# A change to a kernel

A Trainium2 kernel in raw Bass. Each change is traced through the code before it is run; then its result is given, and at the end why.

## The inputs

From the reference program:

~~~python
D_MODEL = 1024
BATCH = 1
SEQ = 512
DEPTH = 1
DEC_BATCH = 1
DEC_SEQ = 64
PAST_LEN = 128
CHUNK = 64
GLA_HEADS = 4
GLA_DK = D_MODEL // (2 * GLA_HEADS)
GLA_DV = D_MODEL // GLA_HEADS
GLA_RANK = 16
GLA_GATE_TAU = 16.0
DSA_HEADS = 8
DSA_KV_HEADS = 2
DSA_HEAD_DIM = 64
IDX_HEADS = 4
IDX_DIM = 64
IDX_SCALE = (IDX_HEADS * IDX_DIM) ** -0.5
TOPK_MAX = 256
QUERY_BLOCK = 128
FFN_DIM = 2816
CONV_W = 3
EPS = 1e-6
IN_SIZES = (GLA_HEADS * GLA_DK, GLA_HEADS * GLA_DK, GLA_HEADS * GLA_DV, GLA_RANK, GLA_HEADS * GLA_DV,
            DSA_HEADS * DSA_HEAD_DIM, DSA_KV_HEADS * DSA_HEAD_DIM, DSA_KV_HEADS * DSA_HEAD_DIM,
            IDX_HEADS * IDX_DIM, IDX_DIM, IDX_HEADS, 2 * D_MODEL)
D_IN = sum(IN_SIZES)
kernel_name = 'gla_dsa_convffn_stream_step'
_drawn_inputs = setup_inputs
def setup_inputs(seed: int = 0) -> dict:
    key = jax.random.key(seed)
    ks = jax.random.split(key, 24)
    nrm = jax.random.normal
    f32 = jnp.float32
    G, hd = DSA_KV_HEADS, DSA_HEAD_DIM
    def gain(k, n):
        return 1.0 + 0.02 * nrm(k, (DEPTH, n), f32)
    return {
        'x_prompt': nrm(ks[0], (BATCH, SEQ, D_MODEL), f32),
        'x_sample': nrm(ks[1], (DEC_BATCH, DEC_SEQ, D_MODEL), f32),
        'cache_k': nrm(ks[2], (DEPTH, DEC_BATCH, PAST_LEN, G, hd), f32),
        'cache_v': nrm(ks[3], (DEPTH, DEC_BATCH, PAST_LEN, G, hd), f32),
        'cache_k_idx': nrm(ks[4], (DEPTH, DEC_BATCH, PAST_LEN, IDX_DIM), f32),
        'state_gla': nrm(ks[5], (DEPTH, DEC_BATCH, GLA_HEADS, GLA_DK, GLA_DV), f32),
        'state_ffn_conv': nrm(ks[6], (DEPTH, DEC_BATCH, CONV_W - 1, 2 * FFN_DIM), f32),
        'attn_pre_norm': gain(ks[7], D_MODEL),
        'w_in': nrm(ks[8], (DEPTH, D_MODEL, D_IN), f32) * D_MODEL ** -0.5,
        'w_gla_gate_up': nrm(ks[9], (DEPTH, GLA_RANK, GLA_HEADS * GLA_DK), f32) * GLA_RANK ** -0.5,
        'b_gla_gate': 0.1 * nrm(ks[10], (DEPTH, GLA_HEADS * GLA_DK), f32),
        'gla_head_norm': gain(ks[11], GLA_DV),
        'w_branch_gla': nrm(ks[12], (DEPTH, GLA_HEADS * GLA_DV, D_MODEL), f32) * (GLA_HEADS * GLA_DV) ** -0.5,
        'w_branch_dsa': nrm(ks[13], (DEPTH, DSA_HEADS * hd, D_MODEL), f32) * (DSA_HEADS * hd) ** -0.5,
        'w_out': nrm(ks[14], (DEPTH, D_MODEL, D_MODEL), f32) * D_MODEL ** -0.5,
        'attn_post_norm': gain(ks[15], D_MODEL),
        'ffn_pre_norm': gain(ks[16], D_MODEL),
        'w_up': nrm(ks[17], (DEPTH, D_MODEL, 2 * FFN_DIM), f32) * D_MODEL ** -0.5,
        'conv_w': nrm(ks[18], (DEPTH, CONV_W, 2 * FFN_DIM), f32) * CONV_W ** -0.5,
        'conv_b': 0.02 * nrm(ks[19], (DEPTH, 2 * FFN_DIM), f32),
        'w_down': nrm(ks[20], (DEPTH, FFN_DIM, D_MODEL), f32) * FFN_DIM ** -0.5,
        'ffn_post_norm': gain(ks[21], D_MODEL),
    }
def setup_inputs(seed=0):
    import zlib
    import numpy as np
    out = dict(_drawn_inputs(seed))
    spreads = {}
    factors = {'gla_head_norm': 3.579,
     'attn_post_norm': 3.464,
     'ffn_pre_norm': 2.861,
     'conv_b': 3.493,
     'ffn_post_norm': 4.74}
    for name, (base, spread) in spreads.items():
        noise = np.random.default_rng([zlib.crc32(name.encode()), seed]).standard_normal(out[name].shape)
        drawn = base * np.exp(spread * noise) if base else spread * noise
        out[name] = __import__('jax').numpy.asarray(drawn.astype(out[name].dtype))
    for name, factor in factors.items():
        out[name] = (out[name] * factor).astype(out[name].dtype)
    return out
~~~

## The kernel

This version passes the check below. Parts that the changes do not touch are left out, as marked.

~~~python
from contextlib import ExitStack
import concourse.bass as bass
from concourse import mybir
F32 = mybir.dt.float32
F32R = mybir.dt.float32r
U32 = mybir.dt.uint32
ACT = mybir.ActivationFunctionType
ALU = mybir.AluOpType
P = 128
D = 1024
KD = D // P
SEQ = 512
DEC = 64
PAST = 128
T = DEC + SEQ
HALF = T // 2
CHUNK = 64
GH, DK, DV = 4, 128, 256
RANK = 16
TAU = 16.0
QH, KVH, HD = 8, 2, 64
# ... lines 22 to 32 left out
TILES = 5
# ... lines 34 to 120 left out
GLA_STEPS = [(s, t) for t in range(TILES) for s in "ab"]
# ... lines 122 to 124 left out
AT_GLA = ATT_SLOTS[-1] + 1
AT_NORM = AT_GLA + len(GLA_STEPS) + 2
def plan_aux():
    aux = {}
    def put(s, op):
        aux.setdefault(s, []).append(op)
    put(2, ("keyt", 0))
    put(AT_IDX - 1, ("isplit", 0))
    for i in range(len(IDX_TILES)):
        if i + 1 < len(IDX_TILES):
            put(AT_IDX + i, ("isplit", i + 1))
        put(AT_IDX + i, ("idx", i))
    put(ATT_SLOTS[NATT] + 1, ("past", 0))
    put(AT_ATT - 1, ("qsplit", 0))
    for n, s in enumerate(ATT_SLOTS):
        put(s, ("att", n))
    for i in range(len(GLA_STEPS)):
        put(AT_GLA + i + (i > 0), ("gla", i))
    put(0, ("coef", 0))
# ... lines 144 to 152 stand in the diff
    while n < len(rounds):
        if SLOTS[s - 1].kind != "z":
            room += 1000 if s < AT_IDX + len(IDX_TILES) else 1600 if s < AT_ATT else ATT_ROOM
        while n < len(rounds) and AT_IDX + rounds[n][0] < s and room > 0:
            put(s, ("topk", rounds[n:n + 1]))
            room -= 2 * width(IDX_TILES[rounds[n][0]]) + 220
# ... lines 159 to 163 left out
    for n, s_ in enumerate(SLOTS):
        if s_.kind == "z":
            put(n, ("soft", s_.i))
            put(n + 1, ("scan", s_.i))
            put(n + 2, ("decay", s_.i))
            put(n + 3, ("apply", s_.i))
# ... lines 170 to 175 left out
OUT_PLAN = [("split", OUT0 + 1), ("split", OUT0 + 2), ("evac", 1, 0), ("evac", 1, 1), ("evac", 1, 2), ("split", OUT0 + 3),
            ("evac", 3, 0), ("residual", 0), ("evac", 3, 1), ("residual", 1), ("norm", 0), ("evac", 3, 2), ("residual", 2),
            ("norm", 1), ("split", OUT0 + 4), ("turned", 0), ("split", OUT0 + 5), ("norm", 2), ("evac", 5, 0), ("evac", 5, 1),
# ... lines 179 to 182 left out
def layer_kernel(nc, A, O):
# ... lines 184 to 186 left out
    with ExitStack() as ctx:
        base = (nc.sbuf_base + 63) // 64 * 64
        def at(name, shape, dtype, offset):
            size = 4
            for d in shape[1:]:
                size *= d
            assert base + offset + size <= nc.sbuf_usable_end, name
            return nc.alloc_sbuf_tensor_at(name, shape, dtype, offset=base + offset)
        def sem(name):
            return ctx.enter_context(nc.semaphore(name))
        ps = ctx.enter_context(nc.psum_tensor("ps", [P, 8, 512], F32))
# ... lines 198 to 204 left out
        ones = at("ones", [P, P], F32, o + 512)
        cmask = at("cmask", [P, GH, P], F32, o + 1024)
        restart = at("restart", [P, T], F32, o + 3072)
        cols = at("cols", [P, 288], F32, o + 5376)
        small = at("small", [P, 128], F32, o + 6528)
        ebl = at("ebl", [P, GH, NCH], F32, o + 7040)
# ... lines 211 to 215 left out
        ghi = at("ghi", [P, KD, T], F32R, o)
        qk = at("qk", [P, 2 * GH, T], F32, o + 20480)
        gq, gk, got = qk[:, 0:GH, :], qk[:, GH:2 * GH, :], qk
        gates_in = at("gates_in", [P, 4, T], F32, o + 20480)
        gpost = at("gpost", [P, D], F32, o + 20480 + 9216)
        gffn = at("gffn", [P, D], F32, o + 20480 + 9216 + 4096)
        o1 = o + 38912
        izr = at("izr", [P, 2, PAST + T], F32R, o1)
        iqt = at("iqt", [P, 2, T], F32, o1 + 5632)
        krem = at("krem", [P, GH, T], F32, o1)
        k_hi = at("k_hi", [P, KVH, PAST + T], F32R, o1 + 10240)
        k_idx = at("k_idx", [P, TILES, 256], F32, o1 + 15872)
# ... lines 228 to 235 stand in the diff
        o2 = o1 + 29856
        aqt = at("aqt", [P, 4, T], F32, o2)
# ... lines 238 to 243 stand in the diff
        o3 = o2 + 28928
        score = [at(f"score{i}", [P, width(tt)], F32, o3 + off)
                 for i, (tt, off) in enumerate(zip(IDX_TILES, (0, 768, 1792, 3328)))]
        bias0 = at("bias0", [P, P], F32, o3 + 5376)
        lg = at("lg", [P, 3, 512], F32, o3 + 5888)
        pt = at("pt", [P, 2, 512], F32, o3 + 12032)
# ... lines 250 to 252 left out
        scm = at("scm", [P, GH, P], F32, o3)
        krem_t = at("krem_t", [P, GH, P], F32, o3 + 2048)
        k_left = at("k_left", [P, GH, P], F32, o3 + 4096)
        k_cross = at("k_cross", [P, GH, P], F32, o3 + 6144)
        q_tile = at("q_tile", [P, GH, P], F32, o3 + 8192)
        dlo = at("dlo", [P, 4, T], F32R, o3)
        silu_in = at("silu_in", [P, 2, T], F32, o3 + 10240)
# ... lines 260 to 278 left out
        wsq, wsum, wfirst, eps = small[:, 56:66], small[:, 68:73], small[:, 76:81], small[:, 84:85]
        table_probe = small[:, 88:89]
        ebl_tile = small[:, 96:96 + GH * TILES].rearrange("p (h t) -> p h t", h=GH)
        col_gate, col_hn = cols[:, 88:92], cols[:, 92:94]
        cw0, cw1, cw2, cbias = cols[:, 0:44], cols[:, 44:88], cols[:, 96:140], cols[:, 140:184]
        cstate = cols[:, 184:272]
        x_loaded = [sem(f"x_loaded{tt}") for tt in range(TILES)]
        gpre_loaded, coefs_loaded, cache_loaded = sem("gpre_loaded"), sem("coefs_loaded"), sem("cache_loaded")
        wgu_loaded, past_loaded = sem("wgu_loaded"), sem("past_loaded")
        raw_loaded = [sem("raw_loaded0"), sem("raw_loaded1")]
        hi_ready, lo_ready, panel_used = sem("hi_ready"), sem("lo_ready"), sem("panel_used")
        act_chain, dve_chain, pool_chain = sem("act_chain"), sem("dve_chain"), sem("pool_chain")
        consts_ready = sem("consts_ready")
        coefs_turned, coefs_ready = sem("coefs_turned"), sem("coefs_ready")
        stats_primed = sem("stats_primed")
        sumsq_ready, root_ready, xn_ready = sem("sumsq_ready"), sem("root_ready"), sem("xn_ready")
        x_turned, xhi_ready, xlo_ready = sem("x_turned"), sem("xhi_ready"), sem("xlo_ready")
        kv_done, kv_copied, keys_turned, keys_ready = sem("kv_done"), sem("kv_copied"), sem("keys_turned"), sem("keys_ready")
        keys_hi, q_hi_ready, q_ready = sem("keys_hi"), sem("q_hi_ready"), sem("q_ready")
        unit_done, unit_free = sem("unit_done"), [sem("unit_free0"), sem("unit_free1")]
        tanh_ready, stage_saved = sem("tanh_ready"), [sem("stage_saved0"), sem("stage_saved1")]
        dots_done, relu_ready, scored = sem("dots_done"), sem("relu_ready"), sem("scored")
        logits_done, masked, probs_ready = sem("logits_done"), sem("masked"), sem("probs_ready")
        probs_turned, pt_ready, pv_done, o_scaled = sem("probs_turned"), sem("pt_ready"), sem("pv_done"), sem("o_scaled")
        o_turned, o_ready = sem("o_turned"), sem("o_ready")
        soft_ready, diff_ready = sem("soft_ready"), sem("diff_ready")
        decay_exp, decay_used = sem("decay_exp"), sem("decay_used")
        gla_a, gla_b = sem("gla_scores_done"), sem("gla_tile_done")
# ... lines 307 to 314 stand in the diff
        merged, mhi_ready, mlo_ready = sem("merged"), sem("mhi_ready"), sem("mlo_ready")
        posts_loaded, x_reloaded = sem("posts_loaded"), sem("x_reloaded")
        wide_done, wide_squared, wide_free, first_half, yroot_ready, x1_ready = (
            sem("wide_done"), sem("wide_squared"), sem("wide_free"), sem("first_half"), sem("yroot_ready"), sem("x1_ready"))
        x1_sq, xroot_ready, xn2_ready = sem("x1_sq"), sem("xroot_ready"), sem("xn2_ready")
        x2_turned, x2hi_ready, x2lo_ready, x1_saved = sem("x2_turned"), sem("x2hi_ready"), sem("x2lo_ready"), sem("x1_saved")
        h_ready, rim_ready, taps_done, ca_ready, gelu_ready, u_ready, uhi_ready, ulo_ready, tails_saved = (
            sem("h_ready"), sem("rim_ready"), sem("taps_done"), sem("ca_ready"), sem("gelu_ready"), sem("u_ready"), sem("uhi_ready"), sem("ulo_ready"), sem("tails_saved"))
        tails_turned, tails_ready, gfin_loaded = sem("tails_turned"), sem("tails_ready"), sem("gfin_loaded")
        x1_loaded = [sem(f"x1_loaded{b}") for b in range(4)]
        tables_in, sample_low, sample_summed = sem("tables_in"), sem("sample_low"), sem("sample_summed")
        out_ready, stored, y_stored = sem("out_ready"), sem("stored"), sem("y_stored")
        w_in, w_up, w_down = A["w_in"][0], A["w_up"][0], A["w_down"][0]
# ... lines 328 to 396 left out
        def _(sp):
            def load_x(tt):
                src = A["x_sample"][0] if tt == 0 else A["x_prompt"][0, P * (tt - 1):P * tt, :]
                sp.dma_start(x_tok[0:rows(tt), tt, :], src).then_inc(x_loaded[tt], 16)
            def load(p):
                if p >= 2:
                    sp.wait_ge(lo_ready, p - 1)
                for d, s in panel_loads(p):
                    sp.dma_start(d, s).then_inc(raw_loaded[p % 2], 16)
            load_x(0)
            sp.dma_start(gpre[:, :], A["attn_pre_norm"][0].partition_broadcast(P)).then_inc(gpre_loaded, 16)
            load_x(1)
            for p in range(UP0 + 2):
                load(p)
                if p == 0:
                    for tt in range(2, TILES):
                        load_x(tt)
                if p == 1:
                    ck, cv = A["cache_k"][0, 0], A["cache_v"][0, 0]
                    sp.dma_start(cache[:, 0, :], ck.rearrange("s g d -> s (g d)")).then_inc(cache_loaded, 16)
# ... lines 417 to 424 stand in the diff
                    sp.wait_ge(lo_ready, UP0 + j - 1)
                    for d, s in up_loads(j, up_slot(r)):
                        sp.dma_start(d, s).then_inc(raw_loaded[up_slot(r)], 16)
            for p in range(DOWN0, NP):
                load(p)
            sp.wait_ge(x1_saved, 16 * TILES)
            sp.wait_ge(h_ready, 2 * KF)
            for tt in range(TILES):
                if tt == 2:
                    sp.wait_ge(ulo_ready, KF)
                    sp.wait_ge(tails_saved, 4 * KF)
                if tt == TILES - 1:
                    sp.wait_ge(out_ready, 1)
                sp.dma_start(x1_back[tt % 4][0:rows(tt), :], x1_dram[tt, 0:rows(tt)]).then_inc(x1_loaded[tt % 4], 16)
            for tt in range(TILES - 2):
                store_result(sp, tt)
            store_result(sp, TILES - 2)
            store_result(sp, TILES - 1)
            sp.wait_ge(y_stored, 16 * TILES)
            sp.wait_ge(stored, 16 * (8 + 2))
        @block.gpsimd
        def _(pool):
# ... lines 447 to 451 left out
            cwt = A["conv_w"][0].rearrange("j (b p) -> j b p", p=P)
            cst = A["state_ffn_conv"][0, 0].rearrange("j (b p) -> j b p", p=P)
# ... lines 454 to 457 left out
            for r, n, t, src in ((0, nb, 0, cwt[0]), (nb, nb, 0, cwt[1]),
                                 (2 * nb, 4, 0, A["b_gla_gate"][0].rearrange("(b p) -> b p", p=P)),
                                 (2 * nb + 4, 2, 0, A["gla_head_norm"].rearrange("l (b p) -> (l b) p", p=P)),
                                 (0, nb, 1, cwt[2]), (nb, nb, 1, A["conv_b"][0].rearrange("(b p) -> b p", p=P)),
                                 (0, nb, 2, cst[0]), (nb, nb, 2, cst[1])):
                pool.dma_start(coef_rows[r:r + n, t, :], src).then_inc(coefs_loaded, 16)
            nc.gpsimd.memset(ones[:, :], 1.0).then_inc(consts_ready, 1)
            link(nc.gpsimd.memset(cmask[:, :, :], 1.0))
            nc.gpsimd.affine_select(out=cmask[:, :, :], in_=cmask[:, :, :], compare_op=ALU.is_ge, fill=0.0, base=0,
# ... lines 467 to 474 stand in the diff
            pool.wait_ge(kv_copied, TILES)
            kp, vp, ip = (O[n][0, 0].rearrange("(t p) g d -> p t (g d)", p=P) if n != "kidx_p" else
                          O[n][0, 0].rearrange("(t p) d -> p t d", p=P) for n in ("k_p", "v_p", "kidx_p"))
            pool.dma_start(kp, k_idx[:, 1:TILES, 0:128]).then_inc(stored, 16)
            pool.dma_start(ip, k_idx[:, 1:TILES, 128:192]).then_inc(stored, 16)
            pool.dma_start(O["k_s"][0, 0].rearrange("s g d -> s (g d)"), k_idx[0:DEC, 0, 0:128]).then_inc(stored, 16)
# ... lines 481 to 484 left out
            for s, slot in enumerate(SLOTS):
# ... lines 486 to 490 left out
                for op, n in AUX.get(s, []):
                    if op == "past":
                        pool.wait_ge(logits_done, NATT)
                        pool.dma_start(state[:, 0, :, :], A["state_gla"][0, 0].rearrange("h d v -> d h v")).then_inc(past_loaded, 16)
                        nc.gpsimd.memset(state[:, 1, :, :], 0.0).then_inc(pads_zero, 1)
                    if op == "gla":
                        step, tt = GLA_STEPS[n]
                        if n == 0:
                            pool.wait_ge(o_ready, len(ATT_TILES))
                            nc.gpsimd.memset(scm[:, :, :], 0.0).then_inc(pads_zero, 1)
                            nc.gpsimd.memset(krem_t[:, :, :], 0.0).then_inc(pads_zero, 1)
                            pool.wait_ge(decay_used, 3 * GH)
                        elif step == "a":
# ... lines 504 to 506 left out
                            nc.gpsimd.tensor_tensor(q_tile[:, :, CHUNK:P], gq[:, :, b:b + CHUNK],
                                                    ebl[:, :, 2 * tt - 1:2 * tt].to_broadcast([P, GH, CHUNK]), ALU.mult).then_inc(q_scaled, 1)
                        if step == "b" and tt + 1 < TILES:
# ... lines 510 to 512 left out
                            nc.gpsimd.tensor_tensor(k_left[:, :, 0:CHUNK], krem[:, :, a:b],
                                                    ebl[:, :, 2 * tt + 2:2 * tt + 3].to_broadcast([P, GH, CHUNK]), ALU.mult).then_inc(k_scaled, 1)
# ... lines 515 to 517 left out
                    if op == "square":
# ... lines 519 to 522 left out
                        else:
                            pool.wait_ge(head_out, n)
# ... lines 525 to 531 left out
            pool.wait_ge(glo_ready, GH)
            for q in range(KD):
# ... lines 534 to 539 left out
                if q == 0:
                    pool.dma_start(gpost[:, :], A["attn_post_norm"][0].partition_broadcast(P)).then_inc(posts_loaded, 16)
                    pool.dma_start(gffn[:, :], A["ffn_pre_norm"][0].partition_broadcast(P)).then_inc(posts_loaded, 16)
# ... lines 543 to 551 left out
            for i in range(2):
                for h in (ha, hb):
                    nc.gpsimd.memset(h[:, i, 2 + DEC:4 + DEC], 0.0).then_inc(pads_zero, 1)
# ... lines 555 to 571 left out
            pool.dma_start(gfin[:, :], A["ffn_post_norm"][0].partition_broadcast(P)).then_inc(gfin_loaded, 16)
# ... lines 573 to 576 left out
        def _(act):
# ... lines 578 to 582 left out
            def split(p):
# ... lines 584 to 589 left out
                nc.scalar.activation(whi[:, p % 2, 0:n], raw[:, p % 2, 0:n], ACT.Copy).then_inc(hi_ready, 1)
# ... lines 591 to 596 left out
            def square(tt):
# ... lines 598 to 601 left out
            def root(tt):
                nc.scalar.activation(rstd[:, tt:tt + 1], ssq[:, tt:tt + 1], ACT.Sqrt, scale=1.0 / D, bias=eps).then_inc(root_ready, 1)
            def turned(tt):
                for kh in range(2):
# ... lines 606 to 608 left out
                    nc.scalar.activation(xhi[:, 4 * kh:4 * kh + 4, tok(tt).start:tok(tt).start + n],
                                         ps[:, 5 + t % 3, :].rearrange("p (k c) -> p k c", k=4)[:, :, 0:n], ACT.Copy).then_inc(xhi_ready, 1)
# ... lines 611 to 621 left out
            for tt in range(TILES):
# ... lines 623 to 625 left out
                nc.scalar.activation(v_low[:, tt, :], ps[:, tt, 192:340], ACT.Copy).then_inc(kv_copied, 1)
            def copy_unit(slot):
# ... lines 628 to 632 left out
                if slot.kind == "aq":
                    nc.scalar.activation(feat(aqt[:, i, :]), src, ACT.Copy).then_inc(free, 1)
                elif slot.kind == "iq":
                    nc.scalar.activation(feat(iqt[:, i, :]), src, ACT.Copy).then_inc(free, 1)
                elif slot.kind == "gq":
                    nc.scalar.activation(feat(gq[:, i, :]), src, ACT.Copy, scale=DK ** -0.5).then_inc(free, 1)
                elif slot.kind == "gk":
                    nc.scalar.activation(feat(gk[:, i, :]), src, ACT.Copy).then_inc(free, 1)
                elif slot.kind == "gv":
                    t0 = slot.part // 2 * 2
                    n = slot.part - t0 + 1
                    nc.scalar.activation(v_tok[:, t0:t0 + n, 256 * i:256 * i + 256], ps[:, pair:pair + n, 0:256],
                                         ACT.Copy).then_inc(free, 1)
                elif slot.kind == "z":
                    if i >= 1:
                        act.wait_ge(decay_used, 3 * i)
                    nc.scalar.activation(feat(tmp[:, 0, :]), src, ACT.Identity, bias=col_gate[:, i:i + 1]).then_inc(free, 1)
                else:
# ... lines 651 to 653 left out
                    nc.scalar.activation(feat(stage[:, n % 2, :]), src, ACT.Tanh, scale=0.5)\
                        .then_inc(tanh_ready if slot.kind == "gr" else free, 1)
            def query_hi(t, g):
                tt = ATT_TILES[t]
                k = rows(tt)
                c = slice(tok(tt).start, tok(tt).start + k)
# ... lines 660 to 665 left out
                half = slice(64 * g, 64 * g + 64)
                nc.scalar.activation(q_split[half, 4 * g:4 * g + 4, 0:k], aqt[half, :, c], ACT.Copy).then_inc(q_hi_ready, 1)
            def aux(op, n):
                if op == "coef":
                    act.wait_ge(coefs_turned, 1)
                    nc.scalar.activation(cols[:, 0:94], ps[:, 7, 0:94], ACT.Copy)
                    nc.scalar.activation(cols[:, 96:272], ps[:, 7, 96:272], ACT.Copy).then_inc(coefs_ready, 1)
                elif op == "keyt":
                    act.wait_ge(keys_turned, 1)
# ... lines 675 to 682 stand in the diff
                            nc.scalar.activation(k_hi[half, g, PAST + DEC:], ps[r, 5, :], ACT.Copy)
                            ins = nc.scalar.activation(k_hi[half, g, 0:PAST + DEC], ps[r, 7, 0:PAST + DEC], ACT.Copy)
                    ins.then_inc(keys_hi, 1)
                elif op == "isplit":
                    c = tok(IDX_TILES[n])
                    if n == 0:
# ... lines 689 to 695 left out
                    nc.scalar.activation(q_split[0:64, f:f + IH:2, :], iqt[0:64, :, c], ACT.Copy)
                    nc.scalar.activation(q_split[64:128, f + 1:f + IH:2, :], iqt[64:128, :, c], ACT.Copy).then_inc(q_hi_ready, 1)
# ... lines 698 to 707 left out
                elif op == "att":
# ... lines 709 to 720 left out
                    if n < NATT:
                        w = width(ATT_TILES[n // QH])
                        act.wait_ge(masked, n + 1)
                        nc.scalar.activation(lg[:, n % 3, 0:w], lg[:, n % 3, 0:w], ACT.Exp, bias=negmax[:, n % 3:n % 3 + 1],
                                             scale=-1.0, accum_out=rowsum[:, n % 4:n % 4 + 1]).then_inc(probs_ready, 1)
# ... lines 726 to 728 left out
                    if m >= 0 and m % QH == QH - 1:
# ... lines 730 to 733 left out
                        nc.scalar.activation(aqt[:, :, tok(tt).start:tok(tt).start + k],
                                             ps[:, 4 + (n + 1) % 2, :].rearrange("p (b c) -> p b c", b=4)[:, :, 0:k], ACT.Copy).then_inc(o_ready, 1)
# ... lines 736 to 741 left out
                elif op == "decay":
                    z, a, b = tmp[:, 0, :], tmp[:, 1, :], tmp[:, 2, :]
                    act.wait_ge(diff_ready, n + 1)
                    nc.scalar.activation(b, b, ACT.Exp, scale=1.0 / TAU).then_inc(decay_exp, 1)
                    nc.scalar.activation(z, a, ACT.Exp, scale=1.0 / TAU).then_inc(decay_exp, 1)
                    link(nc.scalar.activation(ebl[:, n, :], a.rearrange("p (n c) -> p n c", c=CHUNK)[:, :, CHUNK - 1],
                                              ACT.Exp, scale=1.0 / TAU))
                    act.wait_ge(decay_exp, 3 * n + 2)
                    nc.scalar.activation(a, a, ACT.Exp, scale=-1.0 / TAU).then_inc(decay_exp, 1)
                elif op == "gla":
                    step, tt = GLA_STEPS[n]
                    if step == "a":
                        act.wait_ge(gla_a, tt + 1)
                        act.wait_ge(pads_zero, 6)
                        k = rows(tt)
                        nc.scalar.activation(krem_t[0:k, :, :], ps[0:k, 4, :].rearrange("p (h d) -> p h d", h=GH), ACT.Copy)\
                            .then_inc(krem_ready, 1)
                    else:
                        act.wait_ge(gla_b, tt + 1)
                        k = rows(tt)
                        nc.scalar.activation(got[:, :, tok(tt).start:tok(tt).start + k],
                                             ps[:, 6:8, :].rearrange("p a (b c) -> p (a b) c", b=4)[:, :, 0:k], ACT.Copy)\
                            .then_inc(got_copied, 1)
                elif op == "square":
# ... lines 766 to 772 stand in the diff
                        act.wait_ge(head_out, n)
                    nc.scalar.activation(feat(tmp[:, 2, :]), ps[:, 4:6, 0:HALF], ACT.Sqrt, scale=1.0 / DV, bias=eps)\
                        .then_inc(head_root, 1)
                elif op == "gsplit":
                    act.wait_ge(head_out, n + 1)
                    nc.scalar.activation(ghi[:, 2 * n:2 * n + 2, :], got[:, 2 * n:2 * n + 2, :], ACT.Copy).then_inc(ghi_ready, 1)
                elif op == "dsplit":
                    act.wait_ge(stored, 16 * 6)
                    nc.scalar.activation(dhi[:, :, :], aqt[:, :, :], ACT.Copy).then_inc(dhi_ready, 1)
# ... lines 782 to 788 left out
            def branch_split(q, g):
# ... lines 790 to 792 left out
                nc.scalar.activation(whi[:, slot, 0:n], raw[:, slot, 0:n], ACT.Copy).then_inc(hi_ready, 1)
            def merged_hi(q):
                for m in range(2):
                    act.wait_ge(merged, 2 * q + m + 1)
                    nc.scalar.activation(xhi[:, bass.ds(2 * q + m, 1), :], tmp[:, m:m + 1, :], ACT.Copy, scale=0.5)\
# ... lines 798 to 805 left out
            def row_squares(job, t, jk, y):
# ... lines 807 to 811 left out
                if tt == 0:
                    nc.scalar.activation(jk[0:k, 512:1024], ps[DEC:2 * DEC, job.banks[t], :], ACT.Copy).then_inc(sample_low, 1)
# ... lines 814 to 823 left out
            def second_squares(tt):
                act.wait_ge(x1_ready, tt + 1)
                k = rows(tt)
                nc.scalar.activation(junk[0:k, :], x_re[0:k, tt, :], ACT.Square, accum_out=ssq[0:k, tt:tt + 1]).then_inc(x1_sq, 1)
# ... lines 828 to 849 left out
            def up_split(i, r):
# ... lines 851 to 853 left out
                nc.scalar.activation(whi[:, slot, :], raw[:, slot, :], ACT.Copy).then_inc(hi_ready, 1)
            def up_rows(i, r, first=False, down=None):
                j = 2 * i + r
                for g, h in enumerate((ha, hb)):
# ... lines 858 to 864 left out
                    nc.scalar.activation(h[:, r, 4 + HALF:CU], ps[:, pair + 1, 0:HALF], ACT.Copy).then_inc(h_ready, 1)
# ... lines 866 to 872 left out
                nc.scalar.activation(uhi[:, bass.ds(j, 1), :], ca[:, 0:UW].rearrange("p (o c) -> p o c", o=1), ACT.Copy).then_inc(uhi_ready, 1)
# ... lines 874 to 895 left out
        def _(dve):
# ... lines 897 to 901 left out
            def split(p):
# ... lines 903 to 906 left out
                nc.vector.tensor_tensor(wlo[:, p % 2, 0:n], raw[:, p % 2, 0:n], whi[:, p % 2, 0:n].bitcast(F32),
                                        ALU.subtract).then_inc(lo_ready, 1)
# ... lines 909 to 919 left out
            def rest(tt):
                for kh in range(2):
# ... lines 922 to 925 left out
                    nc.vector.tensor_tensor(xlo[:, 4 * kh:4 * kh + 4, c], ps[:, 5 + t % 3, :].rearrange("p (k c) -> p k c", k=4)[:, :, 0:k],
                                            xhi[:, 4 * kh:4 * kh + 4, c].bitcast(F32), ALU.subtract).then_inc(xlo_ready, 1)
# ... lines 928 to 940 left out
            def gla_update(stream, tt):
                for h in range(GH):
                    ins = nc.vector.scalar_tensor_tensor(
                        out=state[:, stream, h, :], in0=state[:, stream, h, :], scalar=ebl_tile[:, h, tt:tt + 1],
                        in1=ps[:, 4 + h // 2, 256 * (h % 2):256 * (h % 2) + 256], op0=ALU.mult, op1=ALU.add)
                ins.then_inc(state_ready, 1)
            def query_lo(t, g):
                tt = ATT_TILES[t]
                k = rows(tt)
                c = slice(tok(tt).start, tok(tt).start + k)
                dve.wait_ge(q_hi_ready, len(IDX_TILES) + 2 * t + g + 1)
                half, other = slice(64 * g, 64 * g + 64), slice(64 - 64 * g, 128 - 64 * g)
                heads = slice(4 * g, 4 * g + 4)
                nc.vector.tensor_tensor(q_split[other, heads, 0:k], aqt[half, :, c], q_split[half, heads, 0:k].bitcast(F32), ALU.subtract)\
                    .then_inc(q_ready, 1)
            def aux(op, n):
                if op == "coef":
                    dve.wait_ge(coefs_ready, 1)
                    link(nc.vector.tensor_scalar(gnh, col_hn, 0.5, None, ALU.mult))
                elif op == "keyt":
                    dve.wait_ge(keys_hi, 1)
                    nc.vector.tensor_tensor(izr[:, 1, PAST + DEC:], ps[:, 6, :], izr[:, 0, PAST + DEC:].bitcast(F32), ALU.subtract)
                    nc.vector.tensor_tensor(izr[:, 1, 0:PAST + DEC], ps[:, 7, PAST + DEC:2 * (PAST + DEC)],
                                            izr[:, 0, 0:PAST + DEC].bitcast(F32), ALU.subtract)
                    for g in range(KVH):
                        r = slice(64 * g, 64 * g + 64)
                        for half in (slice(0, 64), slice(64, 128)):
# ... lines 968 to 974 stand in the diff
                    dve.wait_ge(q_hi_ready, n + 1)
                    nc.vector.tensor_tensor(q_split[64:128, f:f + IH:2, :], iqt[0:64, :, c],
                                            q_split[0:64, f:f + IH:2, :].bitcast(F32), ALU.subtract)
                    nc.vector.tensor_tensor(q_split[0:64, f + 1:f + IH:2, :], iqt[64:128, :, c],
                                            q_split[64:128, f + 1:f + IH:2, :].bitcast(F32), ALU.subtract).then_inc(q_ready, 1)
                elif op == "qsplit":
                    query_lo(n, 0)
                    query_lo(n, 1)
                elif op == "idx":
# ... lines 984 to 988 left out
                    for h in range(1, IH):
                        dve.wait_ge(relu_ready, 4 * n + h + 1)
                        ins = nc.vector.scalar_tensor_tensor(out=sc[:, :], in0=relus[:, h, 0:w], scalar=iws[:, tt, h:h + 1],
                                                             in1=sc[:, :], op0=ALU.mult, op1=ALU.add)
# ... lines 993 to 1005 left out
                elif op == "att":
                    if n < NATT:
# ... lines 1008 to 1011 left out
                        if n == 0:
                            dve.wait_ge(pads_zero, 3)
                        if n >= 3:
                            dve.wait_ge(probs_turned, n - 2)
                        nc.vector.tensor_tensor_reduce(out=lg[:, n % 3, 0:w], in0=ps[:, 4 + n % 2, 0:w], in1=bias[:, 0:w],
                                                       scale=-HD ** -0.5, scalar=3.0e38, op0=ALU.add, op1=ALU.min,
# ... lines 1018 to 1031 left out
                elif op == "scan":
# ... lines 1033 to 1035 left out
                    link(nc.vector.tensor_tensor_scan(a, restart[:, :], z, 0.0, ALU.mult, ALU.add))
                    ac = a.rearrange("p (n c) -> p n c", c=CHUNK)
                    nc.vector.tensor_tensor(b.rearrange("p (n c) -> p n c", c=CHUNK),
                                            ac[:, :, CHUNK - 1:CHUNK].to_broadcast([P, NCH, CHUNK]), ac, ALU.subtract).then_inc(diff_ready, 1)
                elif op == "apply":
                    z, a, b = tmp[:, 0, :], tmp[:, 1, :], tmp[:, 2, :]
# ... lines 1042 to 1047 left out
                elif op == "gla":
                    step, tt = GLA_STEPS[n]
                    if step == "a":
                        if tt == 0:
                            dve.wait_ge(decay_exp, 3 * GH)
                            nc.vector.tensor_copy(ebl_tile[:, :, 0:1], ebl[:, :, 0:1])
                            link(nc.vector.tensor_tensor(ebl_tile[:, :, 1:TILES], ebl[:, :, 1:NCH:2], ebl[:, :, 2:NCH:2], ALU.mult))
                        dve.wait_ge(gla_a, tt + 1)
                        dve.wait_ge(pads_zero, 6)
                        nc.vector.copy_predicated(scm[:, :, :], cmask[:, :, :].bitcast(U32),
                                                  ps[:, 5, :].rearrange("p (h c) -> p h c", h=GH)).then_inc(sc_masked, 1)
                    else:
                        dve.wait_ge(gla_b, tt + 1)
# ... lines 1061 to 1066 stand in the diff
                    link(nc.vector.reciprocal(rs, rs))
                    dve.wait_ge(silu_loaded, 16 * (n + 1))
                    for d in range(2):
                        y = got[:, 2 * n + d, :]
                        link(nc.vector.tensor_tensor(y, y, rs, ALU.mult))
                        ins = nc.vector.scalar_tensor_tensor(out=y, in0=y, scalar=gnh[:, d:d + 1], in1=silu_in[:, d, :],
                                                             op0=ALU.mult, op1=ALU.mult)
                    ins.then_inc(head_out, 1)
                elif op == "gsplit":
                    dve.wait_ge(ghi_ready, n + 1)
                    nc.vector.tensor_tensor(glo[:, 2 * n:2 * n + 2, :], got[:, 2 * n:2 * n + 2, :],
                                            ghi[:, 2 * n:2 * n + 2, :].bitcast(F32), ALU.subtract).then_inc(glo_ready, 1)
                elif op == "dsplit":
                    dve.wait_ge(dhi_ready, 1)
                    nc.vector.tensor_tensor(dlo[:, :, :], aqt[:, :, :], dhi[:, :, :].bitcast(F32), ALU.subtract).then_inc(dlo_ready, 1)
            for s, slot in enumerate(SLOTS):
                if slot.kind == "gr" and slot.ends:
# ... lines 1084 to 1086 left out
                    nc.vector.scalar_tensor_tensor(out=st, in0=st, scalar=1.0, in1=ps[:, pair:pair + 2, 0:HALF],
                                                   op0=ALU.add, op1=ALU.mult).then_inc(unit_free[slot.unit % 2], 1)
# ... lines 1089 to 1097 left out
            def merge(q, first=False):
                for g in range(2):
                    branch_split(q, g)
                    for m in range(2):
# ... lines 1102 to 1114 left out
                        if g == 1:
                            dve.wait_ge(unit_free[b], (UNITS1 + m) // 2 + 2 * q + 2)
                            f = tmp[:, m, :]
                            nc.vector.tensor_tensor(f, f, tmp[:, 2, :], ALU.add).then_inc(merged, 1)
# ... lines 1119 to 1128 left out
            def wide_copy(job, t, y, gain, low, first):
# ... lines 1130 to 1133 left out
                if tt == 0:
                    dve.wait_ge(sample_low, sample_order(job))
                    nc.vector.tensor_tensor(y[0:k, 0, c], src, low[0:k, 512:1024], ALU.add).then_inc(sample_summed, 1)
# ... lines 1137 to 1139 left out
                if first:
                    h = 2 * tt + job.n
                    nc.vector.tensor_scalar(wfirst[0:k, tt:tt + 1], wsq[0:k, h:h + 1], 1.0 / D, EPS, ALU.mult, ALU.add).then_inc(first_half, 1)
# ... lines 1143 to 1147 left out
            def residual(tt, copied):
                k = rows(tt)
                row_scale(tt, 0, copied)
                nc.vector.scalar_tensor_tensor(out=x_re[0:k, tt, :], in0=y_tok[0:k, tt, :], scalar=wsum[0:k, tt:tt + 1],
                                               in1=x_re[0:k, tt, :], op0=ALU.mult, op1=ALU.add).then_inc(x1_ready, 1)
# ... lines 1153 to 1160 left out
            def second_lo(tt):
                k = rows(tt)
                for kh in range(2):
                    c = slice(tok(tt).start, tok(tt).start + k)
                    dve.wait_ge(x2hi_ready, 2 * tt + kh + 1)
                    nc.vector.tensor_tensor(xlo[:, 4 * kh:4 * kh + 4, c],
                                            ps[:, TURN_BANKS[tt][kh], :].rearrange("p (k c) -> p k c", k=4)[:, :, 0:k],
                                            xhi[:, 4 * kh:4 * kh + 4, c].bitcast(F32), ALU.subtract).then_inc(x2lo_ready, 1)
# ... lines 1169 to 1184 left out
            def up_split(i, r):
                slot = up_slot(r)
                dve.wait_ge(hi_ready, UP0 + 2 * i + r + 1)
                nc.vector.tensor_tensor(wlo[:, slot, :], raw[:, slot, :], whi[:, slot, :].bitcast(F32), ALU.subtract).then_inc(lo_ready, 1)
            def up_conv(i, r, first=False, down=None):
                j = 2 * i + r
                for g, (h, c) in enumerate(((ha, ca), (hb, cb))):
# ... lines 1192 to 1199 left out
                    nc.vector.tensor_scalar(cc, hr[:, 2:CU], cw2[:, b], cbias[:, b], ALU.mult, ALU.add).then_inc(taps_done, 1)
# ... lines 1201 to 1218 left out
            dve.wait_ge(pads_zero, 10)
# ... lines 1220 to 1226 left out
            for q, job in enumerate(DOWN_JOBS):
                if q:
                    split(job.panel + 1)
                if job.last:
                    for t in range(TILES):
# ... lines 1232 to 1234 left out
                        if job.n == 1:
# ... lines 1236 to 1238 left out
                            nc.vector.scalar_tensor_tensor(out=y2_tok[0:k, t, :], in0=y2_tok[0:k, t, :], scalar=wsum[0:k, t:t + 1],
                                                           in1=x1_back[t % 4][0:k, :], op0=ALU.mult, op1=ALU.add).then_inc(out_ready, 1)
        @block.tensor
        def _(pe):
# ... lines 1243 to 1266 left out
            def turn(tt):
                k = rows(tt)
                pe.wait_ge(xn_ready, tt + 1)
                for kh in range(2):
                    t = 2 * tt + kh
                    if t >= 3:
                        pe.wait_ge(xlo_ready, t - 2)
# ... lines 1274 to 1277 left out
            def keys_values(p, tt):
                if tt == 0:
                    open_panel(p)
                pe.wait_ge(xlo_ready, 2 * max(tt, 1) + 2)
# ... lines 1282 to 1292 left out
            def main(slot):
                u = slot.unit
                pair = 2 * (u % 2)
                if slot.opens:
                    open_panel(slot.panel)
                starts = slot.part % 2 == 0
                if starts:
                    unit_waits(pe, u)
                    if u < 2:
# ... lines 1302 to 1308 stand in the diff
                elif slot.kind == "gv":
                    ins = moving_weights(ps[:, pair + slot.part % 2, 0:256], slot.panel, 0, KD, 256, xhi, xlo,
                                         tok(slot.part), True, True)
                else:
                    ins = stationary_weights(ps[:, pair + slot.part, 0:HALF], slot.panel, KD, 256, P * (slot.i % 2),
                                             xhi, xlo, slice(HALF * slot.part, HALF * slot.part + HALF))
                if slot.ends:
                    ins.then_inc(unit_done, 1)
            def state_products(kr, tt):
                for h in range(GH):
# ... lines 1319 to 1321 left out
            def outputs_of_state(stream, q):
                for h in range(GH):
# ... lines 1324 to 1327 left out
            def aux(op, n):
# ... lines 1329 to 1333 left out
                elif op == "keyt":
# ... lines 1335 to 1348 left out
                    pe.transpose(ps[0:RANK, 7, 384:448], v_low[0:DEC, 0, 4:20], i64).then_inc(keys_turned, 1)
                elif op == "idx":
                    tt = IDX_TILES[n]
                    w = width(tt)
                    if n == 0:
                        pe.wait_ge(keys_ready, 1)
# ... lines 1355 to 1408 left out
                elif op == "gla":
                    step, tt = GLA_STEPS[n]
                    stream = 0 if tt == 0 else 1
                    if step == "a":
                        if n == 0:
                            pe.wait_ge(decay_used, 3 * GH)
# ... lines 1415 to 1429 left out
                    else:
# ... lines 1431 to 1436 left out
                        for h in range(GH):
# ... lines 1438 to 1442 left out
                        pe.wait_ge(krem_ready, tt + 1)
                        state_products(krem_t, tt).then_inc(gla_b, 1)
                elif op == "norm":
                    pe.wait_ge(sq_ready, n + 1)
                    if n == 0:
                        pe.wait_ge(state_ready, TILES)
# ... lines 1449 to 1457 stand in the diff
                for op, n in AUX.get(s, []):
                    aux(op, n)
            pe.wait_ge(glo_ready, GH)
            pe.wait_ge(dlo_ready, 1)
            with pe.Fori(0, KD // 2) as q:
                for g in range(2):
                    pe.wait_ge(lo_ready, BRANCH0 + 1 + g + 2 * q)
                    xh, xl, kn = (ghi, glo, KD) if g == 0 else (dhi, dlo, 4)
                    for m in range(2):
                        u = UNITS1 + 2 * g + m
                        pe.wait_ge(unit_free[u % 2], u // 2 + 2 * q)
                        for j in range(2):
                            ins = stationary_weights(ps[:, 2 * (u % 2) + j, 0:HALF], BRANCH0 + g, kn, 256, P * m, xh, xl,
                                                     slice(HALF * j, HALF * j + HALF))
# ... lines 1472 to 1556 left out
def kernel(**inputs):
# ... lines 1558 to 1561 left out
    arrays, A, O = {}, {}, {}
    for name in _INS:
        a = np.ascontiguousarray(inputs[name])
        arrays[f"in_{name}"] = a
        A[name] = nc.dram_tensor(f"in_{name}", a.shape, F32, kind="ExternalInput").ap()
    for name, shape in _OUTS:
        O[name] = nc.dram_tensor(f"out_{name}", shape, F32, kind="ExternalOutput").ap()
# ... lines 1569 to 1571 left out
~~~

## The check

Each version is built for the chip and then run in the instruction-level simulator with its race detector on. The run must end, and the outputs must be finite and agree with the reference within bounds. A version can fail by a data race, a semaphore race, a deadlock, NaN or inf, wrong values, a read of memory that it has not written, or a refusal by the build. The simulator fills memory that was never written with NaN and refuses most reads of bytes that still belong to an earlier tile.

## Change 1, to the kernel above

~~~diff
--- before.py
+++ after.py
@@ -144,9 +144,9 @@
     put(AT_NORM, ("dsplit", 0))
     for h in range(GH):
         put(AT_NORM + 4 * h, ("square", h))
-        put(AT_NORM + 4 * h + 1, ("norm", h))
-        put(AT_NORM + 4 * h + 2, ("scale", h))
-        put(AT_NORM + 4 * h + 4, ("gsplit", h))
+        put(AT_NORM + 4 * h + 2, ("norm", h))
+        put(AT_NORM + 4 * h + 3, ("scale", h))
+        put(AT_NORM + 4 * h + 5, ("gsplit", h))
     rounds = [(i, r) for i, tt in enumerate(IDX_TILES) for r in range((TOPK_S if tt == 0 else TOPK_P) // 8)]
     s = AT_IDX + 1
     n, room = 0, 0
@@ -228,8 +228,8 @@
         q_split = at("q_split", [P, QH, P], F32R, o1 + 15872)
         v_low = at("v_low", [P, TILES, 148], F32, o1 + 15872 + 5120)
         cache = at("cache", [P, 3, P], F32, o1 + 23968)
-        glow = at("glow", [P, T], F32, o1 + 25504)
-        wgu = at("wgu", [P, GH * DK], F32, o1 + 27808)
+        glow = at("glow", [P, T], F32R, o1 + 25504)
+        wgu = at("wgu", [P, GH * DK], F32R, o1 + 27808)
         glo = at("glo", [P, KD, T], F32R, o1)
         dhi = at("dhi", [P, 4, T], F32R, o1 + 18432)
         x_re = at("x_re", [P, TILES, D], F32, o1)
@@ -238,6 +238,7 @@
         state = at("state", [P, 2, GH, DV], F32, o2 + 9216)
         k_lo = at("k_lo", [P, KVH, PAST + T], F32R, o2 + 9216)
         tmp = at("tmp", [P, 3, T], F32, o2 + 17408)
+        wgu_in = at("wgu_in", [P, GH * DK], F32, o2 + 17408)
         stage = at("stage", [P, 2, T], F32, o2 + 24320)
         gpre = at("gpre", [P, D], F32, o2 + 24320)
         junk = at("junk", [P, D], F32, o2 + 17408)
@@ -307,8 +308,8 @@
         k_scaled, q_scaled = sem("k_scaled"), sem("q_scaled")
         pads_zero, krem_ready, sc_masked, state_ready, got_copied = (
             sem("pads_zero"), sem("krem_ready"), sem("sc_masked"), sem("state_ready"), sem("got_copied"))
-        sq_ready, norm_summed, head_root, head_out = (
-            sem("sq_ready"), sem("norm_summed"), sem("head_root"), sem("head_out"))
+        sq_made, sq_ready, norm_summed, head_root, head_out = (
+            sem("sq_made"), sem("sq_ready"), sem("norm_summed"), sem("head_root"), sem("head_out"))
         silu_loaded, ghi_ready, glo_ready, dhi_ready, dlo_ready = (
             sem("silu_loaded"), sem("ghi_ready"), sem("glo_ready"), sem("dhi_ready"), sem("dlo_ready"))
         gates_loaded = [sem("gates_loaded0"), sem("gates_loaded1")]
@@ -417,8 +418,8 @@
                     sp.dma_start(cache[:, 1, :], cv.rearrange("s g d -> s (g d)")).then_inc(cache_loaded, 16)
                     for half in range(2):
                         sp.dma_start(cache[:, 2, half * 64:half * 64 + 64], A["cache_k_idx"][0, 0]).then_inc(cache_loaded, 16)
-                    sp.wait_ge(pads_zero, 1)
-                    sp.dma_start(wgu[0:RANK, :], A["w_gla_gate_up"][0]).then_inc(wgu_loaded, 16)
+                    sp.wait_ge(xlo_ready, 2 * TILES)
+                    sp.dma_start(wgu_in[0:RANK, :], A["w_gla_gate_up"][0]).then_inc(wgu_loaded, 16)
             with sp.Fori(1, KF // 2) as i:
                 for r in range(2):
                     j = 2 * i + r
@@ -467,8 +468,8 @@
                                     pattern=[[0, GH], [1, P]], channel_multiplier=-1).then_inc(consts_ready, 1)
             link(nc.gpsimd.memset(restart[:, :], 1.0))
             nc.gpsimd.memset(restart[:, :].rearrange("p (n c) -> p n c", c=CHUNK)[:, :, 0:1], 0.0).then_inc(consts_ready, 1)
-            nc.gpsimd.memset(wgu[:, :], 0.0).then_inc(pads_zero, 1)
-            nc.gpsimd.memset(glow[:, :], 0.0).then_inc(pads_zero, 1)
+            nc.gpsimd.memset(wgu[:, :].bitcast(F32), 0.0).then_inc(pads_zero, 1)
+            nc.gpsimd.memset(glow[:, :].bitcast(F32), 0.0).then_inc(pads_zero, 1)
             pool.wait_ge(coefs_turned, 1)
             link(nc.gpsimd.memset(bias0[:, :], 0.0))
             nc.gpsimd.memset(bias0[0:CHUNK, CHUNK:P], -BIG).then_inc(pads_zero, 1)
@@ -675,8 +676,12 @@
                     act.wait_ge(pads_zero, 2)
                     nc.scalar.activation(izr[:, 0, PAST + DEC:], ps[:, 6, :], ACT.Copy)
                     nc.scalar.activation(izr[:, 0, 0:PAST + DEC], ps[:, 7, PAST + DEC:2 * (PAST + DEC)], ACT.Copy)
-                    nc.scalar.activation(glow[0:RANK, DEC:T], ps[0:RANK, 4, :], ACT.Copy)
-                    nc.scalar.activation(glow[0:RANK, 0:DEC], ps[0:RANK, 7, 384:448], ACT.Copy)
+                    for r in (slice(0, RANK), slice(32, 32 + RANK)):
+                        nc.scalar.activation(glow[r, DEC:T], ps[0:RANK, 4, :], ACT.Copy)
+                        nc.scalar.activation(glow[r, 0:DEC], ps[0:RANK, 7, 384:448], ACT.Copy)
+                    act.wait_ge(wgu_loaded, 16)
+                    nc.scalar.activation(wgu[0:RANK, :], wgu_in[0:RANK, :], ACT.Copy)
+                    nc.scalar.activation(wgu[64:64 + RANK, :], wgu_in[0:RANK, :], ACT.Copy)
                     for g in range(KVH):
                         r = slice(64 * g, 64 * g + 64)
                         for half in (slice(0, 64), slice(64, 128)):
@@ -766,7 +771,7 @@
                     if n >= 1:
                         act.wait_ge(norm_summed, n)
                     act.wait_ge(got_copied, TILES)
-                    nc.scalar.activation(tmp[:, 0:2, :], got[:, 2 * n:2 * n + 2, :], ACT.Square).then_inc(sq_ready, 1)
+                    nc.scalar.activation(tmp[:, 0:2, :], got[:, 2 * n:2 * n + 2, :], ACT.Square).then_inc(sq_made, 1)
                 elif op == "norm":
                     act.wait_ge(norm_summed, n + 1)
                     if n >= 1:
@@ -968,7 +973,10 @@
                             nc.vector.tensor_tensor(k_lo[half, g, PAST + DEC:], ps[r, 5, :], k_hi[r, g, PAST + DEC:].bitcast(F32), ALU.subtract)
                             ins = nc.vector.tensor_tensor(k_lo[half, g, 0:PAST + DEC], ps[r, 7, 0:PAST + DEC],
                                                           k_hi[r, g, 0:PAST + DEC].bitcast(F32), ALU.subtract)
-                    ins.then_inc(keys_ready, 1)
+                    nc.vector.tensor_tensor(wgu[32:32 + RANK, :], wgu_in[0:RANK, :], wgu[0:RANK, :].bitcast(F32), ALU.subtract)
+                    nc.vector.tensor_tensor(glow[64:64 + RANK, DEC:T], ps[0:RANK, 4, :], glow[0:RANK, DEC:T].bitcast(F32), ALU.subtract)
+                    nc.vector.tensor_tensor(glow[64:64 + RANK, 0:DEC], ps[0:RANK, 7, 384:448], glow[0:RANK, 0:DEC].bitcast(F32), ALU.subtract)\
+                        .then_inc(keys_ready, 1)
                 elif op == "isplit":
                     c = tok(IDX_TILES[n])
                     f = IH * (n % 2)
@@ -1061,6 +1069,9 @@
                         if tt >= 2:
                             dve.wait_ge(state_ready, tt)
                         gla_update(0 if tt == 0 else 1, tt)
+                elif op == "square":
+                    dve.wait_ge(sq_made, n + 1)
+                    nc.vector.tensor_tensor(tmp[:, 0, :], tmp[:, 0, :], tmp[:, 1, :], ALU.add).then_inc(sq_ready, 1)
                 elif op == "scale":
                     rs = tmp[:, 2, :]
                     dve.wait_ge(head_root, n + 1)
@@ -1302,7 +1313,7 @@
                         pe.wait_ge(kv_copied, 2 * u + 2)
                 if slot.kind == "z":
                     if slot.i == 0:
-                        pe.wait_ge(wgu_loaded, 16)
+                        pe.wait_ge(keys_ready, 1)
                     for j in range(2):
                         ins = pe.matmul(ps[:, pair + j, 0:HALF], wgu[:, P * slot.i:P * slot.i + P],
                                         glow[:, HALF * j:HALF * j + HALF], start=True, stop=True)
@@ -1449,9 +1460,7 @@
                     else:
                         pe.wait_ge(head_root, n)
                     for j in range(2):
-                        for d in range(2):
-                            ins = pe.matmul(ps[:, 4 + j, 0:HALF], ones[:, :], tmp[:, d, HALF * j:HALF * j + HALF],
-                                            start=(d == 0), stop=(d == 1))
+                        ins = pe.matmul(ps[:, 4 + j, 0:HALF], ones[:, :], tmp[:, 0, HALF * j:HALF * j + HALF], start=True, stop=True)
                     ins.then_inc(norm_summed, 1)
             for s, slot in enumerate(SLOTS):
                 main(slot)
~~~

### Trace

1. Hunks in the diff's order.
- plan_aux: ("norm", h), ("scale", h) and ("gsplit", h) each move one slot later, to AT_NORM+4h+2, +3 and +5.
- glow and wgu become F32R at the same bytes.
- wgu_in is new, 2048 bytes at o2+17408, over tmp and junk.
- sq_made is a new semaphore.
- SP waits xlo_ready 10 instead of pads_zero 1, and loads wgu_in.
- The two pool memsets are bitcast to F32.
- ACT keyt fills glow rows 0:16 and 32:48 and wgu rows 0:16 and 64:80.
- ACT square increments sq_made.
- DVE keyt writes wgu 32:48 and glow 64:80. keys_ready moves to its last instruction.
- A DVE "square" op adds tmp 1 into tmp 0.
- PE at the first z slot waits keys_ready instead of wgu_loaded.
- PE norm does one matmul per j, on banks 4 and 5.

2. Space. wgu_in covers o2+17408 to 19456. k_lo has 2*704*4 = 5632 bytes from o2+9216 and ends at 14848. state ends at 17408. gpre and stage start at 24320. Of the printed buffers only tmp (to 24320) and junk (to 21504) overlap wgu_in. The placements of x_tok, coef_rows and relus are left out. Nothing grows.

3. Does the wgu_in load race with junk? ACT squares x into junk for tiles 0 to 4, followed by sumsq_ready, root_ready, xn_ready, x_turned and xhi_ready, then DVE `.then_inc(xlo_ready, 1)`, two per tile. SP's `sp.wait_ge(xlo_ready, 2 * TILES)` needs 10, reached only after tile 4 went through that chain. All early junk writes come before it. A later junk use, second_squares, belongs to the FFN phase.

4. Can SP's new wait hang? At p=0 SP issues load(0), then x tiles 2 to 4. At p=1 it issues load(1) and the cache loads, and then waits. Tiles 0 and 1 were issued before the loop. xlo_ready 10 needs x tiles, gpre and transposes. keys_values opens a panel p and uses banks 0 to 4, while the turns use 5 to 7. The panels it uses are in hidden lines, but load(2) is the first one held back. The slots' panel 2 load follows the wait and nothing before xlo_ready 10 visibly needs it. The cycle is not there on the printed lines.

5. Who guards the memsets, now that SP's pads_zero wait is gone? The DMA writes wgu_in, which is not memset. ACT writes wgu and glow after `act.wait_ge(pads_zero, 2)`. The increments in pool order are wgu 1, glow 2, and bias0 3, which comes after coefs_turned and a link. Both memsets come before the copies.

6. Readers of wgu_in. ACT executes `act.wait_ge(wgu_loaded, 16)`, the full count of one DMA, then reads rows 0:16, which the DMA wrote. DVE reads them after keys_hi, which the last ACT instruction of keyt raises, so the DMA is ordered transitively. ACT, DVE and SP form no loop: the SP load depends on xlo_ready, raised before keyt.

7. Who overwrites wgu_in first? `tmp[:, 0, :]` is written by ACT in a z slot, after unit_done of that slot, whose matmul comes after `pe.wait_ge(keys_ready, 1)`. That increment is on the final DVE instruction of keyt, after DVE's read of wgu_in. ACT's own reads precede in its queue and reached DVE through keys_hi. Ordered.

8. Could keys_ready at z deadlock, if z came before keyt on PE? PE runs main(s) before aux(s), and keyt is at slot 2. The old z matmul read glow, which ACT fills only after keys_turned, while the wait in its own `z` branch was only wgu_loaded. A passing order therefore had z after a PE wait on keyt's results, as in idx `pe.wait_ge(keys_ready, 1)`. SLOTS is hidden, but z lies behind keyt.

9. Operands. ACT writes start at partitions 0, 32 and 64. The DVE op for wgu has both SBUF inputs starting at partition 0, one quadrant, so the two-quadrant hang in the Trainium skill's VectorE page is not met. The glow ops take one PSUM and one SBUF input, within the limit of one tensor input from PSUM. Output starts 32 and 64 differ from the inputs, as in query_lo. The zeros reach F32R buffers by a memset through `bitcast(F32)`. Would the build refuse an fp32r matmul over bytes last written as F32? The Trainium skill does not say; zero is exact in either form. This stays a small risk.

10. Values. Rows 0:16 give whi*ghi. Rows 32:48 hold wgu_in - whi in wgu and ghi in glow: wlo*ghi. Rows 64:80 hold whi in wgu and glo in glow. All other rows are zero from the memsets. The sum is the three-term split, missing only lo*lo. All 576 columns are covered: 64:576 from bank 4, 0:64 from bank 7 columns 384:448. Both operands are F32R, N is 288 and K is 128.

11. PSUM. DVE now reads bank 4 as well, and bank 7 at columns 384:448. It starts after keys_hi, when ACT has finished with 4, 5 and 7; ACT's next work is on banks 0 to 3 or SBUF. The next PE use of bank 4 is idx, behind keys_ready. No collision appears. Do DVE's inputs have semaphores? wgu[0:16] and glow[0:16] come from ACT through keys_hi. The new instructions do not read what preceding DVE instructions wrote. As for completion, the last DVE instruction carries keys_ready after an in-order FIFO queue.

12. The square chain. n=0: ACT squares into tmp 0:2, sq_made 1; DVE waits 1 and adds in place, sq_ready 1; PE waits 1, reads tmp 0, norm_summed 1. n=1: ACT waits norm_summed 1, whose history includes DVE's read of tmp 1 and PE's read of tmp 0. n=3: sq_made 4, sq_ready 4, after norm_summed 3. Each semaphore has one incrementer. In-place addition at equal addresses has no shifted overlap. Bank sums equal the former two-matmul accumulation, and `start=True` clears each bank's bits by itself. PE waits head_root n before reusing banks 4 and 5.

13. Slot order. Head 0: square 0, norm 2, scale 3, square(1) 4, gsplit(0) 5, norm(1) 6. On DVE, square(1) now precedes gsplit(0), and it needs only ACT's square(1), which needs norm_summed 1 from slot 2. ACT also runs square(1) before gsplit(0), and gsplit(0) waits head_out 1 from slot 3. The got halves differ. norm(1) overwrites tmp 2 after head_out 1. The last gsplit(3) is at AT_NORM+17, one later than before. On the printed lines alone, if len(SLOTS) did not exceed that, `AUX.get(s, [])` would drop it and glo_ready 4 would never come. SLOTS and lines 170 to 175 are hidden, so this is an unresolved risk.

14. After the loop PE waits `glo_ready, GH`, so the later gsplit(3) is still covered. DVE's merge writes tmp after its own gsplit and scale, ordered through that PE wait and unit_done.

15. Weighing: no certain fault was found. Open are the slot count behind gsplit(3), hidden aliases of o2+17408, and the build's view of F32 zeros under F32R. The riskiest new access is the wgu_in DMA under junk and tmp, closed by `sp.wait_ge(xlo_ready, 2 * TILES)` before it and `pe.wait_ge(keys_ready, 1)` after it. The forecast is a pass.

Verdict before the run: it passes the check (chance of passing: 80 in 100).

### Result

The version passed the check. It also gave the right result on a Trainium2 chip.

## Why change 1 passed

A near version failed with a data race:

~~~text
PsumBankConflict: PSUM bank conflict (core 0): DVE READ(ps) and the earlier Activation READ(ps) both use PSUM bank 7, partitions 0-31, and nothing orders them: the earlier instruction is Activation instruction #55 and engine DVE is only synchronized with Activation instructions through #51.
Prior Instruction I-728 : ACT Activation out=[dt.float32r@k_hi_72_set+90112:[[1408, 64], [1, 192]]] in=[dt.float32@ps_set+3584:[[4096, 64], [1, 192]], 0, 1, 0] func=ActivationFunctionType.Copy 
[cut]
~~~

From that version to this one (the hunks that bear on the fault; 2 others are left out):

~~~diff
--- before.py
+++ after.py
@@ -683,5 +682,5 @@
                     act.wait_ge(wgu_loaded, 16)
                     nc.scalar.activation(wgu[0:RANK, :], wgu_in[0:RANK, :], ACT.Copy)
-                    nc.scalar.activation(wgu[64:64 + RANK, :], wgu_in[0:RANK, :], ACT.Copy).then_inc(gates_hi, 1)
+                    nc.scalar.activation(wgu[64:64 + RANK, :], wgu_in[0:RANK, :], ACT.Copy)
                     for g in range(KVH):
                         r = slice(64 * g, 64 * g + 64)
@@ -965,9 +964,4 @@
                     link(nc.vector.tensor_scalar(gnh, col_hn, 0.5, None, ALU.mult))
                 elif op == "keyt":
-                    dve.wait_ge(gates_hi, 1)
-                    nc.vector.tensor_tensor(wgu[32:32 + RANK, :], wgu_in[0:RANK, :], wgu[0:RANK, :].bitcast(F32), ALU.subtract)
-                    nc.vector.tensor_tensor(glow[64:64 + RANK, DEC:T], ps[0:RANK, 4, :], glow[0:RANK, DEC:T].bitcast(F32), ALU.subtract)
-                    nc.vector.tensor_tensor(glow[64:64 + RANK, 0:DEC], ps[0:RANK, 7, 384:448], glow[0:RANK, 0:DEC].bitcast(F32), ALU.subtract)\
-                        .then_inc(gates_split, 1)
                     dve.wait_ge(keys_hi, 1)
                     nc.vector.tensor_tensor(izr[:, 1, PAST + DEC:], ps[:, 6, :], izr[:, 0, PAST + DEC:].bitcast(F32), ALU.subtract)
@@ -980,5 +974,8 @@
                             ins = nc.vector.tensor_tensor(k_lo[half, g, 0:PAST + DEC], ps[r, 7, 0:PAST + DEC],
                                                           k_hi[r, g, 0:PAST + DEC].bitcast(F32), ALU.subtract)
-                    ins.then_inc(keys_ready, 1)
+                    nc.vector.tensor_tensor(wgu[32:32 + RANK, :], wgu_in[0:RANK, :], wgu[0:RANK, :].bitcast(F32), ALU.subtract)
+                    nc.vector.tensor_tensor(glow[64:64 + RANK, DEC:T], ps[0:RANK, 4, :], glow[0:RANK, DEC:T].bitcast(F32), ALU.subtract)
+                    nc.vector.tensor_tensor(glow[64:64 + RANK, 0:DEC], ps[0:RANK, 7, 384:448], glow[0:RANK, 0:DEC].bitcast(F32), ALU.subtract)\
+                        .then_inc(keys_ready, 1)
                 elif op == "isplit":
                     c = tok(IDX_TILES[n])
~~~

The risky place is the end of "keyt", where DVE gained two reads of `ps`: `ps[0:RANK, 4, :]` and `ps[0:RANK, 7, 384:448]`. ACT reads bank 7 there too, in `ps[r, 7, 0:PAST + DEC]`. The columns are disjoint, but the PSUM page counts conflicts per bank and 32-partition quadrant, reads against reads included.

Here `dve.wait_ge(keys_hi, 1)` stands before every DVE read in "keyt", and `ins.then_inc(keys_hi, 1)` sits on ACT's last `k_hi` copy, so ACT has finished with banks 4 to 7.

The near version ran the new subtractions after `dve.wait_ge(gates_hi, 1)`, raised on the second `wgu` copy, with the four pairs of `k_hi` copies still to come. The message fits: DVE is synchronized through Activation #51, and #55 is four later. I-728 reads `ps` from element 3584 = 7 * 512, 192 columns on 64 partitions, and writes `k_hi` at 90112 = 64 * 1408: the g = 0 copy into the upper half. The DVE side is cut; likely it is the `ps[0:RANK, 7, 384:448]` subtraction, the only DVE read of bank 7 that "keyt" made before its wait on `keys_hi`.

The data needed by `z` stays ordered by `keys_ready`, now on the last DVE instruction.

The trace in hindsight. The forecast was right. Step 11 decided it: "It starts after keys_hi, when ACT has finished with 4, 5 and 7", which is what the near version lacked. The recounted numbers hold: 5632 bytes for `k_lo`, `tmp` to 24320, `gsplit` 3 at AT_NORM + 17, and bank 7 columns 384:448.

The pass in simulator and on the chip settles the doubts of steps 9 and 13: the F32 zeros under F32R were accepted, and the later `gsplit` was not dropped. Steps 3, 4, 8 and 13 rested partly on left-out lines (the early squares, the panels, the slot list), as did step 2 for hidden aliases.

To carry over. When an engine gains a PSUM read or moves it before a wait, list every other engine's accesses to that bank in the same 32-partition quadrant, reads and disjoint columns included, and find the semaphore raised after the last of them.
